# A change to a kernel

A Trainium2 kernel in Tile for eight cores. Each change is traced through the code before it is run; then its result is given, and at the end why.

## The inputs

From the reference program:

~~~python
D_MODEL = 1024
BATCH = 1
SEQ = 256
DEPTH = 2
D_MIX = D_MODEL
D_RG = D_MIX // 2
RG_BLOCKS = 8
RG_BLOCK_W = D_RG // RG_BLOCKS
CONV_W = 4
RG_C = 8.0
GLA_HEADS = 4
GLA_VD = D_MIX - D_RG
GLA_KD = GLA_VD // 2
GLA_DK = GLA_KD // GLA_HEADS
GLA_DV = GLA_VD // GLA_HEADS
GLA_RANK = 16
GLA_TAU = 16.0
GLA_CHUNK = 64
D_IN = 2 * D_RG + 2 * GLA_KD + 2 * GLA_VD + GLA_RANK
D_FF = 2816
N_EXPERTS = 8
TOP_K = 2
N_DENSE = (DEPTH + 1) // 2
N_MOE = DEPTH // 2
EPS = 1e-6
kernel_name = "hybrid_rglru_gla_moe_adaln_trunk"
_drawn_inputs = setup_float32
def setup_float32(seed: int = 0) -> dict:
    key = jax.random.key(0)
    ks = jax.random.split(key, 32)
    def nrm(k, shape, scale):
        return scale * jax.random.normal(k, shape, jnp.float32)
    a0 = jax.random.uniform(ks[13], (DEPTH, D_RG), jnp.float32, 0.9, 0.999)
    a_root = a0 ** (1.0 / RG_C)
    rg_lambda = jnp.log(a_root) - jnp.log1p(-a_root)
    return {
        "x": nrm(ks[0], (BATCH, SEQ, D_MODEL), 1.0),
        "c": nrm(ks[1], (BATCH, D_MODEL), 1.0),
        "ada_w": nrm(ks[2], (DEPTH, D_MODEL, 6 * D_MODEL), 0.5 * D_MODEL ** -0.5),
        "ada_b": nrm(ks[3], (DEPTH, 6 * D_MODEL), 0.01),
        "norm_mix_g": 1.0 + nrm(ks[4], (DEPTH, D_MODEL), 0.05),
        "norm_ffn_g": 1.0 + nrm(ks[5], (DEPTH, D_MODEL), 0.05),
        "w_in": nrm(ks[6], (DEPTH, D_MODEL, D_IN), D_MODEL ** -0.5),
        "rg_conv_w": nrm(ks[7], (DEPTH, CONV_W, D_RG), CONV_W ** -0.5),
        "rg_conv_b": nrm(ks[8], (DEPTH, D_RG), 0.01),
        "rg_wa": nrm(ks[9], (DEPTH, RG_BLOCKS, RG_BLOCK_W, RG_BLOCK_W), RG_BLOCK_W ** -0.5),
        "rg_ba": nrm(ks[10], (DEPTH, D_RG), 0.01),
        "rg_wx": nrm(ks[11], (DEPTH, RG_BLOCKS, RG_BLOCK_W, RG_BLOCK_W), RG_BLOCK_W ** -0.5),
        "rg_bx": nrm(ks[12], (DEPTH, D_RG), 0.01),
        "rg_lambda": rg_lambda,
        "gla_wg2": nrm(ks[14], (DEPTH, GLA_RANK, GLA_KD), GLA_RANK ** -0.5),
        "gla_bg": nrm(ks[15], (DEPTH, GLA_KD), 0.1),
        "gla_norm_g": 1.0 + nrm(ks[16], (DEPTH, GLA_DV), 0.05),
        "w_out": nrm(ks[17], (DEPTH, D_MIX, D_MODEL), D_MIX ** -0.5),
        "ffn_w1": nrm(ks[18], (N_DENSE, D_MODEL, D_FF), D_MODEL ** -0.5),
        "ffn_w3": nrm(ks[19], (N_DENSE, D_MODEL, D_FF), D_MODEL ** -0.5),
        "ffn_w2": nrm(ks[20], (N_DENSE, D_FF, D_MODEL), D_FF ** -0.5),
        "router_w": nrm(ks[21], (N_MOE, D_MODEL, N_EXPERTS), D_MODEL ** -0.5),
        "moe_w1": nrm(ks[22], (N_MOE, N_EXPERTS, D_MODEL, D_FF), D_MODEL ** -0.5),
        "moe_w3": nrm(ks[23], (N_MOE, N_EXPERTS, D_MODEL, D_FF), D_MODEL ** -0.5),
        "moe_w2": nrm(ks[24], (N_MOE, N_EXPERTS, D_FF, D_MODEL), D_FF ** -0.5),
        "final_g": 1.0 + nrm(ks[25], (D_MODEL,), 0.05),
    }
def setup_float32(seed=0):
    import zlib
    import numpy as np
    out = dict(_drawn_inputs(seed))
    spreads = {}
    factors = {'rg_conv_b': 4.403, 'rg_ba': 64.0, 'rg_bx': 44.518, 'gla_bg': 3.915, 'gla_norm_g': 3.926}
    for name, (base, spread) in spreads.items():
        noise = np.random.default_rng([zlib.crc32(name.encode()), seed]).standard_normal(out[name].shape)
        drawn = base * np.exp(spread * noise) if base else spread * noise
        out[name] = __import__('jax').numpy.asarray(drawn.astype(out[name].dtype))
    for name, factor in factors.items():
        out[name] = (out[name] * factor).astype(out[name].dtype)
    return out
def setup_inputs():
    return {k: jnp.asarray(v).astype(jnp.bfloat16) for k, v in setup_float32(0).items()}
~~~

## The kernel

This version passes the check below. Parts that the changes do not touch are left out, as marked.

~~~python
import ml_dtypes
import numpy as np
from concourse import mybir
import concourse.bass as bass
BF = mybir.dt.bfloat16
F32 = mybir.dt.float32
I32 = mybir.dt.int32
U8 = mybir.dt.uint8
ACT = mybir.ActivationFunctionType
ALU = mybir.AluOpType
AX = mybir.AxisListType
G8 = [list(range(8))]
ALL = ("core_a", "core_b", "hbm")
# ... lines 14 to 19 stand in the diff
        "ada_w": (None, ALL, None),
        "rg_conv_w": (None, None, ALL),
        "rg_conv_b": (None, ALL),
        "rg_wa": (None, ALL, None, None),
        "rg_ba": (None, ALL),
        "rg_wx": (None, ALL, None, None),
        "rg_bx": (None, ALL),
        "rg_lambda": (None, ALL),
        "gla_wg2": (None, None, ("core_a", "core_b")),
        "gla_bg": (None, ("core_a", "core_b")),
        "gla_norm_g": (None, "hbm"),
# ... lines 31 to 39 stand in the diff
    out = outs[0]
    V, S, T, P, SP = nc.vector, nc.scalar, nc.tensor, nc.gpsimd, nc.sync
    DATA = mybir.DependencyReason.DATA
    def after(i, j, cls=mybir.DependencyClass.NoSync):
        tc.add_manual_dep(i.ins, j.ins.name, mybir.DependencyInfo(cls, DATA), reason="order")
    def table(i):
        S.add_instruction(mybir.InstLoadActFuncSet(
            act_func_set_id=i, name=nc.get_next_instruction_name(), engine=mybir.EngineType.Activation))
    def act(o, i, func, **k):
        return S.activation(o, i, func, **k)
# ... lines 50 to 52 left out
    table(SET_LN_EXP)
    bulk = []
    hold = []
    def load(o, i, ahead=3):
        d_ = SP.dma_start(out=o, in_=i)
        if len(bulk) >= ahead:
            after(d_, bulk[-ahead], mybir.DependencyClass.Sync)
        while hold:
            after(d_, hold.pop(), mybir.DependencyClass.Sync)
        bulk.append(d_)
    jj, ii = np.meshgrid(np.arange(128), np.arange(128), indexing="ij")
    tri = (jj < ii).astype(np.float32)
    iota = np.repeat(np.arange(256, dtype=np.float32)[None, :], 128, axis=0)
# ... lines 66 to 75 stand in the diff
    colc[:64, 1], colc[64:, 1] = 1.5957691216057308, 1.0
    colc[:64, 2], colc[64:, 2] = 1.5957691216057308 * 0.044715, 0.0
    colc[:, 3] = np.float32(1.0 + 2.0 ** -23)
    idc = nc.inline_tensor(np.concatenate([np.eye(128, dtype=np.float32), colc], axis=1), "ident_cols_c")
    pid = SP.partition_id()
    head = pid // 2
    with (
        tc.sbuf_pool(name="cst", bufs=1) as cst,
        tc.sbuf_pool(name="wts", bufs=1) as wts,
        tc.sbuf_pool(name="act", bufs=1) as acp,
        tc.sbuf_pool(name="rot", bufs=2) as rot,
        tc.psum_pool(name="pers", bufs=1) as pers,
        tc.psum_pool(name="ps", bufs=4) as psp,
    ):
        def psf():
            return psp.tile([128, 512], F32, tag="ps", name="psf")
        def psb():
            return psp.tile([128, 1024], BF, tag="ps", name="psb")
        bank = [pers.tile([128, 512], F32, name=f"bank{i}") for i in range(4)]
        cT = cst.tile([128, 1], BF, name="cT")
        SP.dma_start(out=cT[:], in_=ins["c"].rearrange("o p -> p o"))
        xt = acp.tile([128, 2, 1024], BF, tag="E0", name="xt")
        SP.dma_start(out=xt[:, 0, :], in_=ins["x"][0, 0:128, :])
        adaw = [[None] * 3 for _ in range(2)]
        for l in range(2):
            for q in range(3):
                adaw[l][q] = wts.tile([128, 2048], BF, tag=f"A{l}{q}", name=f"adaw{l}{q}")
        idcol = cst.tile([128, 136], F32, name="idcol")
        idf, col = idcol[:, 0:128], idcol[:, 128:136]
        AB = cst.tile([96, 128], BF, name="AB")
        SP.dma_start(out=adaw[0][0][:], in_=ins["ada_w"][0, :, 0:2048])
        SP.dma_start(out=xt[:, 1, :], in_=ins["x"][0, 128:256, :])
        NR = cst.tile([40, 128], BF, name="NR")
        VR = cst.tile([32, 128], BF, name="VR")
        WMt = cst.tile([64, 2, 192], BF, name="WM")
        WM = [WMt[:, l] for l in range(2)]
        wg2t = cst.tile([16, 2, 64], BF, name="wg2")
        wg2 = [wg2t[:, l] for l in range(2)]
        mask = cst.tile([128, 384], U8, name="mask")
        rw = cst.tile([128, 8, 8], BF, name="rw")
        ti = cst.tile([128, 384], BF, name="ti")
        trib, iotab = ti[:, 0:128], ti[:, 128:384]
        xo = acp.tile([32, 1024], BF, tag="rc0", name="xo")
        V.memset(VR[:], 0.0)
        SP.dma_start(out=VR[6:14, 0:64], in_=ins["rg_conv_w"].rearrange("l t c -> (l t) c"))
        SP.dma_start(out=VR[0:2, 0:64], in_=ins["rg_lambda"][:, :])
        SP.dma_start(out=VR[4:6, 0:64], in_=ins["rg_conv_b"][:, :])
        SP.dma_start(out=NR[0:16, :], in_=ins["norm_mix_g"].rearrange("l (k p) -> (l k) p", p=128))
        def small_loads_a():
            P.dma_start(out=idcol[:], in_=idc[:, :])
            P.dma_start(out=AB[:], in_=ins["ada_b"].rearrange("l (j p) -> (l j) p", p=128))
            P.dma_start(out=VR[2:4, 0:64], in_=ins["rg_bx"][:, :])
            P.dma_start(out=VR[2:4, 64:128], in_=ins["rg_ba"][:, :])
            P.dma_start(out=VR[14:16, 0:64], in_=ins["gla_bg"][:, :])
            P.dma_start(out=VR[16:18, 64:128], in_=ins["gla_norm_g"][:, :])
            P.dma_start(out=WMt[:, :, 0:64], in_=ins["rg_wx"][:, 0].rearrange("l p e -> p l e"))
            P.dma_start(out=WMt[:, :, 64:128], in_=ins["rg_wa"][:, 0].rearrange("l p e -> p l e"))
            P.dma_start(out=wg2t[:], in_=ins["gla_wg2"].rearrange("l p c -> p l c"))
        def small_loads_c():
            P.dma_start(out=mask[:], in_=mskc[:, :])
            P.dma_start(out=ti[:], in_=tic[:, :])
            P.dma_start(out=NR[16:32, :], in_=ins["norm_ffn_g"].rearrange("l (k p) -> (l k) p", p=128))
            P.dma_start(out=NR[32:40, :], in_=ins["final_g"].rearrange("(k p) -> k p", p=128))
            P.dma_start(out=rw[:], in_=ins["router_w"][0].rearrange("(k p) e -> p k e", p=128))
        win, wout, wfr = [None] * 2, [None] * 2, [None] * 2
        def load_win(l):
            w = wts.tile([128, 8, 512], BF, tag=f"win{l}", name=f"win{l}")
            wf = cst.tile([128, 8, 16], BF, name=f"wf{l}")
            win[l], wfr[l] = w, wf
            src = ins["w_in"][l].rearrange("(k p) c -> p k c", p=128)
# ... lines 146 to 154 left out
            return [lambda: load(wf[:], src[:, :, 2560:2576])] + [
                lambda o=o, c0=c0, n=n: load(w[:, :, o:o + n], src[:, :, bass.ds(c0, n)]) for o, c0, n in cols]
        def load_wout(l):
            wo = wts.tile([128, 1024], BF, tag=f"wout{l}", name=f"wout{l}")
            wout[l] = wo
            return [lambda: load(wo[0:64, :], ins["w_out"][l, bass.ds(pid * 64, 64), :]),
                    lambda: load(wo[64:128, :], ins["w_out"][l, bass.ds(512 + pid * 64, 64), :])]
        for f_ in load_win(0):
            f_()
        SP.dma_start(out=xo[:], in_=ins["x"][0, bass.ds(pid * 32, 32), :])
        for q in (1, 2):
            load(adaw[0][q][:], ins["ada_w"][0, :, q * 2048:(q + 1) * 2048])
        for f_ in load_wout(0):
            f_()
        w1s = wts.tile([128, 2816], BF, tag="F1", name="w1s")
        w3s = wts.tile([128, 2816], BF, tag="F3", name="w3s")
        w2s = wts.tile([128, 3072], BF, tag="F2", name="w2s")
        w1v, w3v = (t[:].rearrange("p (k c) -> p k c", k=8) for t in (w1s, w3s))
        w2v = w2s[:].rearrange("p (m c) -> p m c", m=3)
        load(w1v, ins["ffn_w1"][0].rearrange("(k p) c -> p k c", p=128))
        load(w3v, ins["ffn_w3"][0].rearrange("(k p) c -> p k c", p=128))
# ... lines 176 to 182 stand in the diff
        todo += w1_ + load_wout(1) + [
            lambda: load(ohs[:], ohc[bass.ds(pid, 1), :, :].rearrange("o p e -> (o p) e"))]
        def loads(n, dep):
            hold.append(dep)
# ... lines 187 to 215 stand in the diff
        ones = cst.tile([128, 128], BF, name="ones")
        rx = acp.tile([64, 260], BF, name="rx")
        sT = acp.tile([128, 384], BF, name="sT")
        La = acp.tile([64, 256], F32, name="La")
        cs = cst.tile([128, 4], F32, name="cs")
        cact = cst.tile([128, 1], BF, name="cact")
        epst = cst.tile([128, 1], F32, name="epst")[:]
        mods = [cst.tile([128, 48], F32, name=f"mod{l}") for l in range(2)]
        Am = [cst.tile([128, 8], F32, name=f"Am{l}") for l in range(2)]
        Af = [cst.tile([128, 8], F32, name=f"Af{l}") for l in range(2)]
        ng = cst.tile([128, 72], F32, name="ng")
# ... lines 227 to 234 left out
        def mod_tiles(n, tag):
            mp = cst.tile([128, n], F32, name=f"mp{tag}")
            mr = cst.tile([128, 8, 48], F32, tag="mr", name=f"mr{tag}")
            return mp[:], mr[:].rearrange("p r f -> p (r f)")[:, 0:8 * n].rearrange("p (r f) -> p r f", r=8)
        def mod_mm(l, q0, q1, mp):
            n = (q1 - q0) * 16
            pm = psf()
            T.matmul(pm[:, 0:n], AB[:], id8[:, l * 48 + q0 * 16:l * 48 + q1 * 16], start=True, stop=False, skip_group_check=True)
            for q in range(q0, q1):
                for j in range(16):
                    cidx = (q - q0) * 16 + j
                    T.matmul(pm[:, cidx:cidx + 1], adaw[l][q][:, j * 128:(j + 1) * 128], cact[:], start=False, stop=True, skip_group_check=True)
            V.tensor_copy(mp, pm[:, 0:n])
        def mod_sum(l, q0, q1, mv):
            V.tensor_reduce(mods[l][:, q0 * 16:q1 * 16], mv.rearrange("p r f -> p f r"), AX.X, ALU.add)
        def mkA(dst, l, m, goff):
            V.scalar_tensor_tensor(dst[:], mods[l][:, m * 8:(m + 1) * 8], 1.0, ng[:, goff:goff + 8], ALU.add, ALU.mult)
        fold = {}
        def fold_f(l, part=None):
            if part in (None, 0):
                pw = psb()
                for k in range(8):
                    T.transpose(pw[0:16, k * 128:(k + 1) * 128], wfr[l][:, k, :], idb[:])
                fold[l] = acp.tile([16, 1024], BF, tag="rc1", name="wft")
                act(fold[l][:], pw[0:16, :], ACT.Copy)
            if part in (None, 1):
                pf = psf()
                for k in range(8):
                    T.matmul(pf[:, k * 64:(k + 1) * 64], fold[l][:, k * 128:(k + 1) * 128], wg2[l], start=True, stop=True)
                act(win[l][:, :, 0:64], pf[:].rearrange("p (k c) -> p k c", k=8), ACT.Copy)
        WT, bri, cneg = [], [], []
        sp_ = {}
        def small_a(l):
            V.tensor_copy(WM[l][:, 128:192], idf[0:64, 0:64])
            wt = cst.tile([64, 4, 192], BF, name=f"WT{l}")
            for t in range(4):
                V.tensor_scalar(wt[:, t, :], WM[l], vt[0:64, 6 + l * 4 + t:7 + l * 4 + t], None, ALU.mult)
            WT.append(wt)
            cbb = cst.tile([64, 1], BF, name=f"cbb{l}")
            V.tensor_copy(cbb[:], vt[0:64, 4 + l:5 + l])
            sp_[l] = cbb
        def small_b(l):
            cbb = sp_[l]
            y = cst.tile([64, 6], F32, name=f"sp{l}")
# ... lines 279 to 281 left out
            pb = psf()
            T.matmul(pb[:, 0:1], WM[l][:, 0:128], cbb[:], start=True, stop=True)
            b = cst.tile([128, 1], F32, name=f"bri{l}")
            V.tensor_tensor(b[:], pb[:, 0:1], vt[:, 2 + l:3 + l], ALU.add)
            bri.append(b)
            V.tensor_scalar(y[:, 3:4], vt[0:64, l:l + 1], -1.0, 0.0, ALU.mult, ALU.max)
            V.tensor_tensor(y[:, 4:5], y[:, 3:4], y[:, 2:3], ALU.add)
            cn = cst.tile([64, 2], F32, name=f"cneg{l}")
            V.tensor_scalar(cn[:, 0:1], y[:, 4:5], -8.0, None, ALU.mult)
            V.tensor_scalar(cn[:, 1:2], y[:, 4:5], -16.0, None, ALU.mult)
            cneg.append(cn)
        def warm(n, rhs=None, o=None):
            rhs = ti[:] if rhs is None else rhs
            pw_ = psf() if o is None else o
            for _ in range(n):
                T.matmul(pw_[:, 0:rhs.shape[1]], ones[:], rhs, start=True, stop=True)
        xn = acp.tile([128, 2, 1024], BF, tag="E1", name="xn")
        ssx = cst.tile([128, 8], F32, name="ssx")
# ... lines 300 to 305 left out
        V.memset(ones[:], 1.0)
        V.memset(rx[:], 0.0)
        for i in range(4):
            V.memset(bank[i][:, 256:512], 0.0)
        P.memset(La[:], 0.0)
        V.tensor_scalar(cs[:, 3:4], cT[:], -40.0, None, ALU.max)
        act(cs[:, 0:1], cs[:, 3:4], ACT.Exp, scale=-1.0)
        V.tensor_scalar(cs[:, 1:2], cs[:, 0:1], 1.0, None, ALU.add)
        V.reciprocal(cs[:, 2:3], cs[:, 1:2])
        V.tensor_mul(cact[:], cs[:, 2:3], cs[:, 3:4])
        V.tensor_copy(idb[:], idf)
        V.tensor_scalar(id8[:], idf[0:96, 0:96], 0.125, None, ALU.mult)
        def norm_x(i):
            if i == 0:
                V.scalar_tensor_tensor(xn[:, i, :], xt[:, i, :], 1.0, xt[:, i, :], ALU.mult, ALU.mult, accum_out=ssx[:, i:i + 1])
# ... lines 321 to 324 left out
        def scale_x(i):
            V.tensor_scalar(xn[:, i, :], xt[:, i, :], ssx[:, 4 + i:5 + i], None, ALU.mult)
        pks = [psb(), psb()]
        def turn_x(i):
            for k in range(8):
                T.transpose(pks[k // 4][:, (k % 4) * 256 + i * 128:(k % 4) * 256 + (i + 1) * 128], xn[:, i, k * 128:(k + 1) * 128], idb[:])
        warm(12, rhs=sT[:], o=bank[0])
# ... lines 332 to 335 left out
        with tc.collective(replica_groups=G8, shared_outs=[mv], sems=1) as cc:
# ... lines 337 to 339 left out
            pt2 = psb()
            T.transpose(pt2[:, 0:32], VR[:, :], idb[0:32, 0:32])
            T.transpose(pt2[:, 32:48], NR[0:16, :], idb[0:16, 0:16])
# ... lines 343 to 351 left out
            warm(3, rhs=sT[:], o=bank[0])
# ... lines 353 to 355 left out
        for k in (0, 4, 1, 5, 2, 3, 6, 7):
            src = pks[k // 4][:, (k % 4) * 256:(k % 4 + 1) * 256]
            if k in (0, 1, 2, 3, 7):
                V.tensor_scalar(hT[k], src, Am[0][:, k:k + 1], mods[0][:, k:k + 1], ALU.mult, ALU.add)
            else:
                act(hT[k], src, ACT.Identity, bias=mods[0][:, k:k + 1], scale=Am[0][:, k:k + 1])
        small_b(0)
        def late():
            po = psb()
            for k in range(8):
                T.transpose(po[:, k * 32:(k + 1) * 32], xo[:, k * 128:(k + 1) * 128], idb[0:32, 0:32])
            V.tensor_copy(xT[:].rearrange("p k t -> p (k t)"), po[:, 0:256])
            pt = psb()
            T.transpose(pt[:, 0:40], NR[:, :], idb[0:40, 0:40])
            V.tensor_copy(ng[:, 16:40], pt[:, 16:40])
        def b3(ap, n):
            return ap.unsqueeze(2).to_broadcast([ap.shape[0], ap.shape[1], n])
        def t256(tag, p=128, dt=F32):
            return acp.tile([128, 256 if dt == F32 else 512], dt, tag=tag, name=tag)
        def mixer(l, rhs, tok, between=None):
            w = win[l]
            z1, z3, z2, zv = bank
# ... lines 378 to 385 left out
            V.tensor_scalar(t2, z1[0:64, 0:256], bg, 0.0, ALU.add, ALU.min)
# ... lines 387 to 389 left out
            xc, gq = t256("m7"), t256("m8")
            V.tensor_tensor_scan(bs, t2, t1, 0.0, ALU.add, ALU.subtract)
# ... lines 392 to 394 left out
            P.tensor_scalar(gq[:], gq[:], col[:, 2:3], col[:, 1:2], ALU.mult, ALU.add)
            P.tensor_tensor(gq[:], gq[:], xc[:], ALU.mult)
            pri, pu = psf(), psf()
# ... lines 398 to 409 left out
            V.tensor_tensor(d.rearrange("p (c t) -> p c t", t=64), bs4, bs4[:, :, 31:32].to_broadcast([64, 4, 64]), ALU.subtract)
# ... lines 411 to 413 left out
            V.tensor_scalar(sx[:], pri[:, 0:256], bri[l][:], -40.0, ALU.add, ALU.max)
            C = acp.tile([64, 4, 4], F32, name="C")
            V.tensor_tensor(C[:], bs4[:, :, 31:32].to_broadcast([64, 4, 4]), bs4[:, :, 31].unsqueeze(1).to_broadcast([64, 4, 4]), ALU.subtract)
# ... lines 417 to 429 left out
            V.tensor_tensor(kl[:].rearrange("p c t -> p (c t)"), z2[64:128, 0:256], e2, ALU.mult)
            V.scalar_tensor_tensor(ql[:], z2[0:64, 0:256], 0.125, e1, ALU.mult, ALU.mult)
            kk = [None]
            for m, n in ((1, 2), (2, 2), (3, 4)):
                t_ = acp.tile([64, n, 64], BF, name=f"kk{m}")
                V.tensor_tensor(t_[:], kl[:, 0:n, :], C[:, m, 0:n].unsqueeze(2).to_broadcast([64, n, 64]), ALU.mult)
                kk.append(t_)
# ... lines 437 to 444 left out
            pss = psf()
# ... lines 446 to 452 left out
            if tok is None:
                pv = psb()
                for i in range(2):
                    T.transpose(pv[:, i * 128:(i + 1) * 128], vf[:, i * 128:(i + 1) * 128], idb[:])
# ... lines 457 to 460 left out
            V.scalar_tensor_tensor(y, La[:], 0.5, sx[0:64, :], ALU.mult, ALU.subtract)
            act(y, y, ACT.Exp)
            V.scalar_tensor_tensor(gq[:], gq[:], vt[:, 16 + l:17 + l], xc[:], ALU.mult, ALU.mult)
            oT = psf()
# ... lines 465 to 470 left out
            pn = psf()
            T.matmul(pn[:, 0:256], ones[:], osq[:], start=True, stop=True)
            V.scalar_tensor_tensor(y, pu[0:64, 0:256], vt[0:64, 4 + l:5 + l], y, ALU.add, ALU.mult)
            V.tensor_tensor(gq[64:128, :], oT[0:64, 0:256], gq[64:128, :], ALU.mult)
            hh = t256("m3")[0:64, :]
            V.tensor_tensor_scan(hh, a, y, 0.0, ALU.mult, ALU.add)
            rs = t256("m4")[64:128, :]
            act(rs, pn[64:128, 0:256], ACT.Ln, bias=epst[64:128, :], scale=1.0 / 128)
            act(rs, rs, ACT.Exp, scale=-0.5)
            mix = acp.tile([128, 256], BF, name="mix")
            V.tensor_tensor(mix[0:64, :], hh, gq[0:64, :], ALU.mult)
            V.tensor_tensor(mix[64:128, :], gq[64:128, :], rs, ALU.mult)
            warm(5, rhs=ti[:])
            return mix
        class Reduce:
            def __init__(self, extra=None):
                self.extra = extra
                self.snd = [rot.tile([128, 8, 4, 32], BF, name="snd") for _ in range(2)]
# ... lines 489 to 496 left out
            def put(self, g, pt_, perm=False):
                h, o = g // 2, (g % 2) * 2
                dst = self.snd[h][:, :, o:o + 2, :].rearrange("p s k t -> p k s t")
                src = pt_[:, 0:512].rearrange("p (k s t) -> p k s t", k=2, s=8)
                if g % 2 == 0:
                    V.tensor_copy(dst, src)
                else:
                    self.last = act(dst, src, ACT.Copy)
# ... lines 505 to 508 left out
            def finish(self, nwarm=0):
# ... lines 510 to 516 left out
                for h in range(2):
                    pr = psf()
                    for r in range(8):
                        T.matmul(pr[:, 0:128], idb[:], self.rcv[h][:, r, :], start=r == 0, stop=r == 7)
                    self.prs[h] = pr
        sent = []
        def residual(rd, gt, h):
            k4 = slice(h * 4, h * 4 + 4)
            tm = rot.tile([128, 4, 32], F32, name="tm")
            V.tensor_tensor(tm[:], rd.prs[h][:, 0:128].rearrange("p (k t) -> p k t", k=4), b3(gt[:, k4], 32), ALU.mult)
            V.tensor_tensor(xT[:, k4, :], xT[:, k4, :], tm[:], ALU.add)
        def resid_norm(rd, gt, A, nwarm=0):
            xs = acp.tile([128, 8, 32], BF, name="xs")
            xa = acp.tile([128, 8, 32], F32, name="xa")
            pn = psf()
            for h in range(2):
                k4 = slice(h * 4, h * 4 + 4)
                residual(rd, gt, h)
                act(xs[:, k4, :], xT[:, k4, :], ACT.Square)
                V.tensor_tensor(xa[:, k4, :], xT[:, k4, :], b3(A[:, k4], 32), ALU.mult)
            for k in range(8):
                T.matmul(pn[:, 0:32], ones[:], xs[:, k, :], start=k == 0, stop=k == 7)
            rs = rot.tile([128, 32], F32, name="rsn")
            act(rs[:], pn[:, 0:32], ACT.Ln, bias=epst, scale=1.0 / 1024)
            act(rs[:], rs[:], ACT.Exp, scale=-0.5)
            if nwarm:
                warm(nwarm)
            return xa, rs
        def mul_rs(dst, xa, rs, h):
            k4 = slice(h * 4, h * 4 + 4)
            V.tensor_tensor(dst, xa[:, k4, :], rs[:].unsqueeze(1).to_broadcast([128, 4, 32]), ALU.mult)
        def norm_gather(l, xa, rs, sh, tag, fill=None):
            ev = acp.tile([128, 2, 8, 4, 32], BF, tag=tag, name="ev")
            h = acp.tile([128, 2, 4, 32], BF, tag="hs", name="hsend")
# ... lines 551 to 558 stand in the diff
                if fill is not None:
                    fill()
                for f in range(2):
                    cc.wait_inc(cc.sems[f], inc, acquire=[o[f]])
            return lambda k: ev[:, k // 4, :, k % 4, :]
        def wout_partial(l, mix, rd):
            for g in range(4):
                pt_ = psf()
                for u in range(2):
                    k = g * 2 + u
                    T.matmul(pt_[:, u * 256:(u + 1) * 256], wout[l][:, k * 128:(k + 1) * 128], mix[:], start=True, stop=True)
                rd.put(g, pt_)
# ... lines 571 to 575 left out
        def early():
            late()
            rds.append(Reduce(ex))
# ... lines 579 to 588 left out
        xa, rs = resid_norm(rd, mods[0][:, 16:24], Af[0])
        exc = []
        def next_layer():
            fold_f(1, 0)
            exc.extend(mod_tiles(48, "c"))
            mod_mm(1, 0, 3, exc[0])
            fold_f(1, 1)
# ... lines 596 to 602 stand in the diff
                for k in range(8):
                    T.matmul(pa[0:n, j * 256:(j + 1) * 256], wv[:, k, o:o + n], evk(k), start=k == 0, stop=k == 7)
            ft = rot.tile([128, 256], F32, tag="r1k", name="ft")
            act(ft[0:n, :], pa[0:n, 0:256], ACT.Silu)
            V.tensor_tensor(fa[0:n, m, :], ft[0:n, :], pa[0:n, 256:512], ALU.mult)
        table(SET_LN_EXP)
        rd = Reduce(exc)
        rd.send_extra()
        for g in range(4):
            pt_ = psf()
            for u_ in range(2):
                kk = g * 2 + u_
                for m, n in enumerate((128, 128, 96)):
                    T.matmul(pt_[:, u_ * 256:(u_ + 1) * 256], w2v[0:n, m, kk * 128:(kk + 1) * 128], fa[0:n, m, :], start=m == 0, stop=m == 2)
            rd.put(g, pt_)
            if g % 2:
                rd.send(g // 2)
        loads(2, rd.last)
        rd.finish(5)
        mod_sum(1, 0, 3, exc[1])
        mkA(Am[1], 1, 1, 8)
        mkA(Af[1], 1, 4, 24)
# ... lines 625 to 630 stand in the diff
        P.tensor_copy(rwf[:], rw[:])
        rd = wout_partial(1, mix, rds[0])
        loads(5, rd.last)
        rd.finish(5)
# ... lines 635 to 777 stand in the diff
                rd.put(k // 2, p_)
                if k % 4 == 3:
                    rd.send(k // 4)
        for s_ in range(10):
            if s_ < 8:
                down(s_)
            if 0 <= s_ - 1 < 8:
# ... lines 785 to 790 left out
        pn = psf()
        pfn = psb()
# ... lines 793 to 795 left out
        for h in range(2):
            k4 = slice(h * 4, h * 4 + 4)
            residual(rd, gm, h)
            act(xs[:, k4, :], xT[:, k4, :], ACT.Square)
            V.tensor_tensor(xab[:, k4, :], xT[:, k4, :], b3(fg[:, k4], 32), ALU.mult)
        for k in range(4):
            T.transpose(pfn[0:32, k * 128:(k + 1) * 128], xab[:, k, :], idb[:])
        for k in range(8):
            T.matmul(pn[0:32, 0:1], xs[:, k, :], ones[:, 0:1], start=k == 0, stop=k == 7)
        for k in range(4, 8):
            T.transpose(pfn[0:32, k * 128:(k + 1) * 128], xab[:, k, :], idb[:])
        rs = rot.tile([128, 32], F32, name="rsn")[0:32, 0:1]
        act(rs, pn[0:32, 0:1], ACT.Ln, bias=epst[0:32, :], scale=1.0 / 1024)
        act(rs, rs, ACT.Exp, scale=-0.5)
        with tc.collective(replica_groups=G8, shared_outs=[fe[:, 0], fe[:, 1]], sems=2) as cc:
            for f in range(2):
                fo = acp.tile([32, 512], BF, tag=f"rc{f}", name=f"fo{f}")
                if f == 0:
                    V.tensor_scalar(fo[:], pfn[0:32, 0:512], rs, None, ALU.mult)
                else:
                    act(fo[:], pfn[0:32, 512:1024], ACT.Copy, scale=rs)
# ... lines 817 to 823 left out
~~~

## The check

Each version is built for the chip and then run in the instruction-level simulator with its race detector on. The run must end, and the outputs must be finite and agree with the reference within bounds. A version can fail by a data race, a semaphore race, a deadlock, NaN or inf, wrong values, a read of memory that it has not written, or a refusal by the build. The simulator fills memory that was never written with NaN and refuses most reads of bytes that still belong to an earlier tile. Tile gives a tile its slot at its first write; tiles of one tag take their slots in the order in which the code first writes them, while other ready work may be reordered; a deadlock over slots is found when the kernel is built.

## Change 1, to the kernel above

~~~diff
--- before.py
+++ after.py
@@ -14,6 +14,9 @@
 EPS = 1e-6
 SET_LN_EXP = 6
 SET_SILU = 18
+NE = 4
+FE = 704
+MT = [(o, 128) for o in range(0, 640, 128)] + [(576, 64)]
 def input_shard_spec():
     return {
         "c": (None, ALL),
@@ -31,9 +34,9 @@
         "ffn_w1": (None, None, ALL),
         "ffn_w3": (None, None, ALL),
         "ffn_w2": (None, ALL, None),
-        "moe_w1": (None, ("core_a", "core_b"), None, "hbm"),
-        "moe_w3": (None, ("core_a", "core_b"), None, "hbm"),
-        "moe_w2": (None, ("core_a", "core_b"), "hbm", None),
+        "moe_w1": (None, "core_a", None, ("core_b", "hbm")),
+        "moe_w3": (None, "core_a", None, ("core_b", "hbm")),
+        "moe_w2": (None, "core_a", ("core_b", "hbm"), None),
     }
 def kernel(tc, ins, outs):
     nc = tc.nc
@@ -66,10 +69,10 @@
     tic = nc.inline_tensor(np.concatenate([tri, iota], axis=1).astype(ml_dtypes.bfloat16), "tri_iota_c")
     low = (jj <= ii).astype(np.uint8)
     mskc = nc.inline_tensor(np.concatenate([low, np.ones((128, 128), np.uint8), low], axis=1), "mask_c")
-    oh = np.zeros((8, 128, 16), np.float32)
+    oh = np.zeros((8, 128, NE * 8), np.float32)
     for p in range(8):
-        for e in range(2):
-            oh[p, :, e * 8 + 2 * (p // 2) + e] = 1.0
+        for e in range(NE):
+            oh[p, :, e * 8 + NE * (p // 4) + e] = 1.0
     ohc = nc.inline_tensor(oh, "onehot_c")
     colc = np.zeros((128, 8), np.float32)
     colc[:64, 0], colc[64:, 0] = -8.0, -40.0
@@ -176,7 +179,7 @@
         load(w2v[:, 0:2, :], ins["ffn_w2"][0, 0:256, :].rearrange("(m p) c -> p m c", p=128))
         load(w2v[0:96, 2, :], ins["ffn_w2"][0, 256:352, :])
         load(adaw[1][0][:], ins["ada_w"][1, :, 0:2048])
-        ohs = cst.tile([128, 16], F32, name="ohs")
+        ohs = cst.tile([128, NE * 8], F32, name="ohs")
         w1_ = load_win(1)
         todo = [w1_.pop(0)]
         todo += [lambda q=q: load(adaw[1][q][:], ins["ada_w"][1, :, q * 2048:(q + 1) * 2048]) for q in (1, 2)]
@@ -187,29 +190,41 @@
             for _ in range(min(n, len(todo))):
                 todo.pop(0)()
             hold.clear()
-        mw1 = [[None] * 8 for _ in range(2)]
-        mw3 = [[None] * 8 for _ in range(2)]
-        mw2 = [None] * 22
-        def load_moe13(e, k):
-            for nm, d in (("moe_w1", mw1), ("moe_w3", mw3)):
-                t = wts.tile([128, 1408], BF, name=f"{nm}{e}{k}")
-                d[e][k] = t[:]
-                todo.append(lambda t=t, nm=nm: load(t[:], ins[nm][0, e, k * 128:(k + 1) * 128, :]))
-        for e in range(2):
-            for k in range(8):
-                load_moe13(e, k)
-        def load_moe2(u0, n, tag, width):
-            t = wts.tile([128, width], BF, tag=tag, name=f"mw2_{u0}")
+        mw1 = [[None] * 8 for _ in range(NE)]
+        mw3 = [[None] * 8 for _ in range(NE)]
+        mw2 = [[None] * len(MT) for _ in range(NE)]
+        def load_moe13(e, kp):
+            t = wts.tile([128, 4 * FE], BF, name=f"mw13_{e}{kp}")
+            for i, (nm, d) in enumerate((("moe_w1", mw1), ("moe_w3", mw3))):
+                for u in range(2):
+                    d[e][2 * kp + u] = t[:, (2 * i + u) * FE:(2 * i + u + 1) * FE]
+                src = ins[nm][0, e, kp * 256:(kp + 1) * 256, :].rearrange("(k p) c -> p k c", p=128)
+                dst = t[:, 2 * i * FE:(2 * i + 2) * FE].rearrange("p (k c) -> p k c", k=2)
+                todo.append(lambda dst=dst, src=src: load(dst, src))
+        for e in range(NE):
+            for kp in range(4):
+                load_moe13(e, kp)
+        def load_moe2(parts, tag, width):
+            t = wts.tile([128, width], BF, tag=tag, name=f"mw2_{tag}")
+            n = sum(p_[2] for p_ in parts)
             v = t[:, 0:n * 1024].rearrange("p (m c) -> p m c", c=1024)
-            for i in range(n):
-                mw2[u0 + i] = v[:, i, :]
-            spans = [(max(u0, 11 * e), min(u0 + n, 11 * e + 11), e) for e in range(2)]
+            jobs = []
+            u = 0
+            for e, m0, cnt_ in parts:
+                for i in range(cnt_):
+                    mw2[e][m0 + i] = v[:, u + i, :]
+                full = [m for m in range(m0, m0 + cnt_) if MT[m][1] == 128]
+                if full:
+                    jobs.append((v[:, u:u + len(full)], e, full[0] * 128, len(full), 128))
+                if len(full) < cnt_:
+                    jobs.append((v[64:128, u + cnt_ - 1:u + cnt_], e, 640, 1, 64))
+                    P.memset(v[0:64, u + cnt_ - 1, :], 0.0)
+                u += cnt_
             def go(h):
                 c = slice(h * 256, h * 256 + 256)
-                for a0, a1, e in spans:
-                    if a1 > a0:
-                        src = ins["moe_w2"][0, e, (a0 - 11 * e) * 128:(a1 - 11 * e) * 128, c]
-                        load(v[:, a0 - u0:a1 - u0, c], src.rearrange("(m p) c -> p m c", p=128))
+                for dst, e, r0, n_, w_ in jobs:
+                    src = ins["moe_w2"][0, e, r0:r0 + n_ * w_, c]
+                    load(dst[:, :, c], src.rearrange("(m p) c -> p m c", p=w_), 8)
             return go
         idb = cst.tile([128, 128], BF, name="idb")
         id8 = cst.tile([96, 96], BF, name="id8")
@@ -551,8 +566,9 @@
             o = [ev[:, f].rearrange("p r k t -> p r (k t)") for f in range(2)]
             with tc.collective(replica_groups=G8, shared_outs=o, sems=2) as cc:
                 for f in range(2):
+                    mul_rs(xa[:, f * 4:f * 4 + 4, :], xa, rs, f)
+                for f in range(2):
                     k4 = slice(f * 4, f * 4 + 4)
-                    mul_rs(xa[:, k4, :], xa, rs, f)
                     sent.append(V.tensor_tensor(h[:, f], xa[:, k4, :], b3(sh[:, k4], 32), ALU.add))
                     inc = cc.remote_dma_broadcast_einops(
                         o[f], h[:, f].rearrange("p k t -> p (k t)"), remote_sem=cc.sems[f], repeat="R p f -> S p R f")
@@ -596,7 +612,7 @@
             table(SET_SILU)
         evk = norm_gather(0, xa, rs, mods[0][:, 24:32], "E0", next_layer)
         loads(13, sent[-1])
-        fa = acp.tile([128, 3, 256], BF, name="fa")
+        fa = acp.tile([128, 3, 256], BF, tag="fa", name="fa")
         for m, (o, n) in enumerate(((0, 128), (128, 128), (256, 96))):
             pa = psf()
             for j, wv in enumerate((w1v, w3v)):
@@ -625,6 +641,10 @@
         xa, rs = resid_norm(rd, mods[0][:, 40:48], Am[1])
         evk1 = norm_gather(1, xa, rs, mods[1][:, 0:8], "E1", lambda: warm(10))
         loads(11, sent[-1])
+        goes = [load_moe2([(0, 0, 4)], "win0", 4096), load_moe2([(0, 4, 2)], "A00", 2048)]
+        for i, tag in enumerate(("A01", "A02", "A10", "A11", "A12", "F1", "F3")):
+            goes.append(load_moe2([(1 + i // 3, i % 3 * 2, 2)], tag, {"F": 2816, "A": 2048}[tag[0]]))
+        goes += [load_moe2([(3, 2, 3)], "F2", 3072), load_moe2([(3, 5, 1)], "w2x", 1024)]
         rds = []
         mix = mixer(1, evk1, None, lambda: rds.append(Reduce()))
         rwf = cst.tile([128, 8, 8], F32, name="rwf")
@@ -635,143 +655,160 @@
         xa, rs = resid_norm(rd, mods[1][:, 16:24], Af[1], 4)
         h2b = acp.tile([128, 8, 32], BF, tag="hs", name="h2b")
         pl = psf()
-        pt_ = psb()
+        pth = [psb(), psb()]
         hg = [acp.tile([128, 2, 512 + 8 * f], BF, tag=f"E{2 * f}", name=f"hg{f}") for f in range(2)]
         pay = [acp.tile([32, 512 + 8 * f], BF, tag=f"rc{f}", name=f"pay{f}") for f in range(2)]
         lg = acp.tile([32, 64], F32, name="lg")
         with tc.collective(replica_groups=G8, shared_outs=[t[:] for t in hg], sems=2) as cc:
             for f in range(2):
+                mul_rs(xa[:, f * 4:f * 4 + 4, :], xa, rs, f)
+            for f in range(2):
                 k4 = slice(f * 4, f * 4 + 4)
-                mul_rs(xa[:, k4, :], xa, rs, f)
                 V.tensor_tensor(xa[:, k4, :], xa[:, k4, :], b3(mods[1][:, 24 + f * 4:28 + f * 4], 32), ALU.add)
-            P.tensor_copy(h2b[:, 0:4, :], xa[:, 0:4, :])
-            act(h2b[:, 4:8, :], xa[:, 4:8, :], ACT.Copy)
-            for k in range(4):
-                T.matmul(pl[0:32, 0:8], xa[:, k, :], rwf[:, k, :], start=k == 0, stop=False)
-            for k in range(4, 8):
-                T.matmul(pl[0:32, 0:8], xa[:, k, :], rwf[:, k, :], start=False, stop=k == 7)
-            for k in range(4):
-                T.transpose(pt_[0:32, k * 128:(k + 1) * 128], h2b[:, k, :], idb[:])
-            for k in range(4, 8):
-                T.transpose(pt_[0:32, k * 128:(k + 1) * 128], h2b[:, k, :], idb[:])
+                act(h2b[:, k4, :], xa[:, k4, :], ACT.Copy)
+                for k in range(f * 4, f * 4 + 4):
+                    T.matmul(pl[0:32, 0:8], xa[:, k, :], rwf[:, k, :], start=k == 0, stop=k == 7)
+            for k in range(8):
+                T.transpose(pth[k // 4][0:32, (k % 4) * 128:(k % 4 + 1) * 128], h2b[:, k, :], idb[:])
             V.max(lg[:, 8:16], pl[0:32, 0:8])
             V.tensor_scalar(lg[:, 16:17], lg[:, 8:9], -1.0, None, ALU.mult)
-            act(pay[0][:], pt_[0:32, 0:512], ACT.Copy)
             act(lg[:, 24:32], pl[0:32, 0:8], ACT.Exp, bias=lg[:, 16:17])
+            act(pay[0][:], pth[0][0:32, 0:512], ACT.Copy)
             inc = [cc.remote_dma_broadcast_einops(
                 hg[0][:], pay[0][:], remote_sem=cc.sems[0], repeat="R (a j) f -> S (R a) j f", sizes={"j": 2})]
-            V.tensor_copy(pay[1][:, 0:512], pt_[0:32, 512:1024])
+            table(SET_SILU)
             V.scalar_tensor_tensor(lg[:, 32:40], pl[0:32, 0:8], lg[:, 9:10], lg[:, 24:32], ALU.is_ge, ALU.mult, accum_out=lg[:, 18:19])
+            V.tensor_copy(pay[1][:, 0:512], pth[1][0:32, 0:512])
             V.reciprocal(lg[:, 19:20], lg[:, 18:19])
             i_pay = V.tensor_scalar(pay[1][:, 512:520], lg[:, 32:40], lg[:, 19:20], None, ALU.mult)
-            table(SET_SILU)
             inc.append(cc.remote_dma_broadcast_einops(
                 hg[1][:], pay[1][:], remote_sem=cc.sems[1], repeat="R (a j) f -> S (R a) j f", sizes={"j": 2}))
             warm(8)
             for f in range(2):
                 cc.wait_inc(cc.sems[f], inc[f], acquire=[hg[f][:]])
-        gs = acp.tile([128, 2, 2, 8], F32, name="gs")
-        i_gs = V.tensor_tensor(gs[:], hg[1][:, :, 512:520].unsqueeze(2).to_broadcast([128, 2, 2, 8]),
-                               ohs[:].rearrange("p (e f) -> p e f", e=2).unsqueeze(1).to_broadcast([128, 2, 2, 8]), ALU.mult)
+        gs = acp.tile([128, 2, NE, 8], F32, name="gs")
+        for j in range(2):
+            V.tensor_tensor(gs[:, j], hg[1][:, j, 512:520].unsqueeze(1).to_broadcast([128, NE, 8]),
+                            ohs[:].rearrange("p (e f) -> p e f", e=NE), ALU.mult)
         loads(99, i_pay)
-        goes = [load_moe2(0, 4, "win0", 4096)]
-        for i in range(6):
-            goes.append(load_moe2(4 + 2 * i, 2, f"A{i // 3}{i % 3}", 2048))
-        for i, (tag, n) in enumerate((("F1", 2816), ("F3", 2816), ("F2", 3072))):
-            goes.append(load_moe2(16 + 2 * i, 2, tag, n))
         for h in range(4):
             for go in goes:
                 go(h)
-        gt = acp.tile([128, 2, 2], F32, name="gt")
+        gt = acp.tile([128, 2, NE], F32, name="gt")
         V.tensor_reduce(gt[:], gs[:], AX.X, ALU.add)
-        selb = acp.tile([128, 2, 2], BF, name="selb")
+        selb = acp.tile([128, 2, NE], BF, name="selb")
         V.tensor_scalar(selb[:], gt[:], 0.0, None, ALU.is_gt)
-        sel = acp.tile([128, 2, 2], F32, name="sel")
+        sel = acp.tile([128, 2, NE], F32, name="sel")
         V.tensor_scalar(sel[:], gt[:], 0.0, None, ALU.is_gt)
         pp = psf()
-        T.matmul(pp[:, 4:6], ones[:], selb[:, 0, :], start=True, stop=False, skip_group_check=True)
-        T.matmul(pp[:, 4:6], ones[:], selb[:, 1, :], start=False, stop=True, skip_group_check=True)
-        T.matmul(pp[:, 0:2], trib, selb[:, 0, :], start=False, stop=True, skip_group_check=True)
-        T.matmul(pp[:, 2:4], ones[:], selb[:, 0, :], start=False, stop=False, skip_group_check=True)
-        T.matmul(pp[:, 2:4], trib, selb[:, 1, :], start=False, stop=True, skip_group_check=True)
-        cnt = acp.tile([1, 4], I32, name="cnt")
-        V.tensor_scalar(cnt[:, 0:2], pp[0:1, 4:6], 1.0, None, ALU.max)
-        pos = acp.tile([128, 2, 2], F32, name="pos")
-        V.tensor_copy(pos[:].rearrange("p a b -> p (a b)"), pp[:, 0:4])
+        c0 = slice(2 * NE, 3 * NE)
+        T.matmul(pp[:, c0], ones[:], selb[:, 0, :], start=True, stop=False, skip_group_check=True)
+        T.matmul(pp[:, c0], ones[:], selb[:, 1, :], start=False, stop=True, skip_group_check=True)
+        T.matmul(pp[:, 0:NE], trib, selb[:, 0, :], start=False, stop=True, skip_group_check=True)
+        T.matmul(pp[:, NE:2 * NE], ones[:], selb[:, 0, :], start=False, stop=False, skip_group_check=True)
+        T.matmul(pp[:, NE:2 * NE], trib, selb[:, 1, :], start=False, stop=True, skip_group_check=True)
+        cnt = acp.tile([1, 2], I32, name="cnt")
+        V.tensor_scalar(cnt[:, 0:1], pp[0:1, 2 * NE:2 * NE + 1], 1.0, None, ALU.max)
+        pos = acp.tile([128, 2, NE], F32, name="pos")
+        V.tensor_copy(pos[:].rearrange("p a b -> p (a b)"), pp[:, 0:2 * NE])
         G = wts.tile([128, 2, 2, 256], BF, tag="wout0", name="G")
-        for e in range(2):
+        Gw = wts.tile([128, 2, 2, 256], BF, tag="wout1", name="Gw")
+        GT = acp.tile([128, 8, 256], BF, tag="E1", name="GT")
+        def one_hots(e):
             for j in range(2):
-                V.tensor_scalar(G[:, j, e, :], iotab, pos[:, j, e:e + 1], sel[:, j, e:e + 1], ALU.is_equal, ALU.mult)
-        cntf = acp.tile([1, 2], F32, name="cntf")
-        V.tensor_scalar(cntf[:], pp[0:1, 4:6], 128.5, 255.0, ALU.is_gt, ALU.mult)
-        V.tensor_scalar(cnt[:, 2:4], cntf[:], 1.0, None, ALU.add)
-        sr = [T.shape_register(e) for e in range(4)]
-        def count(i):
-            n = T.value_load(cnt[0:1, i:i + 1], min_val=1, max_val=256)
-            T.move_shape([sr[i]], [[(1, n)]])
-        for e in range(2):
-            count(e)
+                V.tensor_scalar(G[:, e % 2, j, :], iotab, pos[:, j, e:e + 1], sel[:, j, e:e + 1], ALU.is_equal, ALU.mult)
+            for j in range(2):
+                P.tensor_scalar(Gw[:, e % 2, j, :], iotab, pos[:, j, e:e + 1], gt[:, j, e:e + 1], ALU.is_equal, ALU.mult)
+        one_hots(0)
+        cntf = acp.tile([1, 2 * NE], F32, name="cntf")
+        V.tensor_scalar(cntf[:, 0:NE], pp[0:1, c0], 1.0, -1.0, ALU.max, ALU.add)
+        V.scalar_tensor_tensor(cntf[:, NE:NE + 1], cntf[:, 2:3], 256.0, cntf[:, 1:2], ALU.mult, ALU.add)
+        V.scalar_tensor_tensor(cnt[:, 1:2], cntf[:, 3:4], 65536.0, cntf[:, NE:NE + 1], ALU.mult, ALU.add)
+        sr = [T.shape_register(e) for e in range(2 * NE)]
         def dmm(e, o, lhsT, rhs, **k):
             T.matmul(o.shape_from_register(sr[e]), lhsT, rhs.shape_from_register(sr[e]), **k)
-        xg = [acp.tile([128, 512], BF, tag=f"m{k}", name=f"xg{k}") for k in range(8)]
-        for k in range(8):
-            b = bank[k % 4]
-            for e in range(2):
-                for j in range(2):
-                    dmm(e, b[:, e * 256:(e + 1) * 256], hg[k // 4][:, j, (k % 4) * 128:(k % 4 + 1) * 128], G[:, j, e, :], start=j == 0, stop=j == 1)
-            if k % 2 == 0:
-                V.tensor_copy(xg[k][:], b[:])
-            else:
-                act(xg[k][:], b[:], ACT.Copy)
-        Gw = wts.tile([128, 2, 2, 256], BF, tag="wout1", name="Gw")
-        for e in range(2):
-            for j in range(2):
-                P.tensor_scalar(Gw[:, j, e, :], iotab, pos[:, j, e:e + 1], gt[:, j, e:e + 1], ALU.is_equal, ALU.mult)
-        GT = acp.tile([128, 8, 256], BF, tag="E1", name="GT")
-        ma_ = wts.tile([128, 8, 2, 256], BF, tag="win1", name="ma")
-        ma = [ma_[:, m] for m in range(8)] + [acp.tile([128, 2, 256], BF, tag=f"m{m}", name=f"ma{m}")[:] for m in (8, 9, 10)]
+        xg = {}
+        turns = iter(range(10 ** 6))
+        def next_bank():
+            return bank[next(turns) % 4]
+        def gather(e):
+            for kp in range(4):
+                b = next_bank()
+                for u in range(2):
+                    k = kp * 2 + u
+                    for j in range(2):
+                        dmm(e, b[:, u * 256:(u + 1) * 256], hg[k // 4][:, j, (k % 4) * 128:(k % 4 + 1) * 128], G[:, e % 2, j, :], start=j == 0, stop=j == 1)
+                xg[e, kp] = acp.tile([128, 512], BF, tag=f"m{e % 2 * 4 + kp}", name=f"xg{e}{kp}")
+                if kp % 2 == 0:
+                    act(xg[e, kp][:], b[:], ACT.Copy)
+                else:
+                    V.tensor_copy(xg[e, kp][:], b[:])
+        n0 = T.value_load(cnt[0:1, 0:1], min_val=1, max_val=256)
+        T.move_shape([sr[0]], [[(1, n0)]])
+        gather(0)
+        nw = T.value_load(cnt[0:1, 1:2], min_val=0, max_val=2 ** 24 - 1)
+        ns = [n0, nw % 256 + 1, nw // 256 % 256 + 1, nw // 65536 + 1]
+        for e in range(1, NE):
+            T.move_shape([sr[e]], [[(1, ns[e])]])
+        for e in range(NE):
+            T.move_shape([sr[NE + e]], [[(1, (ns[e] + 127) // 256 * 255 + 1)]])
+        ma_ = wts.tile([128, 16, 256], BF, tag="win1", name="ma")
+        mas = [ma_[:, i] for i in range(16)]
+        for tag in ("m8", "m9", "m10", "fa"):
+            t = acp.tile([128, 3 if tag == "fa" else 2, 256], BF, tag=tag, name=f"ma_{tag}")
+            mas += [t[:, 0], t[:, 1]]
         it = 0
-        for e in range(2):
-            count(2 + e)
-            for m in range(11):
-                b = bank[it % 4]
-                it += 1
+        for e in range(NE):
+            for m, (mo, mw) in enumerate(MT):
+                b = next_bank()
                 for j, w in enumerate((mw1, mw3)):
                     for k in range(8):
-                        dmm(e, b[:, j * 256:(j + 1) * 256], w[e][k][:, m * 128:(m + 1) * 128], xg[k][:, e * 256:(e + 1) * 256], start=k == 0, stop=k == 7)
+                        dmm(e, b[:, j * 256:(j + 1) * 256], w[e][k][:, mo:mo + 128], xg[e, k // 2][:, (k % 2) * 256:(k % 2 + 1) * 256], start=k == 0, stop=k == 7)
                 ft = rot.tile([128, 256], F32, tag="r1k", name="ft")
                 act(ft[:], b[:, 0:256], ACT.Silu)
-                V.tensor_tensor(ma[m][:, e, :], ft[:], b[:, 256:512], ALU.mult)
-            pg = psb()
-            for s in range(2):
-                for j in range(2):
-                    T.transpose(pg[:, s * 256 + j * 128:s * 256 + (j + 1) * 128], Gw[:, j, e, s * 128:(s + 1) * 128], idb[:])
-            V.tensor_copy(GT[:, e * 2:e * 2 + 2, :].rearrange("p s (a j) -> p s j a", j=2),
-                          pg[:, 0:512].rearrange("p (s j a) -> p s j a", s=2, j=2))
+                V.tensor_tensor(mas[it], ft[:], b[:, 256:512], ALU.mult)
+                it += 1
+                if e + 1 < NE and m == 0:
+                    one_hots(e + 1)
+                if e + 1 < NE and m == 2:
+                    gather(e + 1)
+                if m == 3:
+                    pg = psb()
+                    for s in range(2):
+                        for j in range(2):
+                            T.transpose(pg[:, s * 256 + j * 128:s * 256 + (j + 1) * 128], Gw[:, e % 2, j, s * 128:(s + 1) * 128], idb[:])
+                    V.tensor_copy(GT[:, e * 2:e * 2 + 2, :].rearrange("p s (a j) -> p s j a", j=2),
+                                  pg[:, 0:512].rearrange("p (s j a) -> p s j a", s=2, j=2))
         table(SET_LN_EXP)
         rd = Reduce()
-        ys_, py_, y_, pts = {}, {}, {}, {}
+        ys_, y_, pts = {}, {}, {}
         def down(k):
-            b = bank[k % 4]
-            for e in range(2):
-                for m in range(11):
-                    dmm(e, b[:, e * 256:(e + 1) * 256], mw2[e * 11 + m][:, k * 128:(k + 1) * 128], ma[m][:, e, :], start=m == 0, stop=m == 10)
-            y_[k] = rot.tile([128, 512], BF, tag="r1k", name="y")
-            act(y_[k][:], b[:], ACT.Copy)
+            for g in range(2):
+                b = bank[(2 * k + g) % 4]
+                for i in range(2):
+                    e = 2 * g + i
+                    for m, (mo, mw) in enumerate(MT):
+                        dmm(e, b[:, i * 256:(i + 1) * 256], mw2[e][m][:, k * 128:(k + 1) * 128], mas[e * len(MT) + m], start=m == 0, stop=m == len(MT) - 1)
+                y_[k, g] = acp.tile([128, 512], BF, tag=f"m{k % 2 * 2 + g}", name="y")
+                if k == 7 and g == 1:
+                    V.tensor_copy(y_[k, g][:], b[:])
+                else:
+                    act(y_[k, g][:], b[:], ACT.Copy)
         def turn(k):
             py = psb()
-            for s in range(4):
-                T.transpose(py[:, s * 128:(s + 1) * 128], y_[k][:, s * 128:(s + 1) * 128], idb[:])
-            ys_[k] = rot.tile([128, 512], BF, name="ys")
-            V.tensor_copy(ys_[k][:], py[:, 0:512])
+            for g in range(2):
+                for s in range(4):
+                    T.transpose(py[:, (g * 4 + s) * 128:(g * 4 + s + 1) * 128], y_[k, g][:, s * 128:(s + 1) * 128], idb[:])
+                ys_[k, g] = acp.tile([128, 512], BF, tag=f"m{4 + k % 2 * 2 + g}", name="ys")
+                V.tensor_copy(ys_[k, g][:], py[:, g * 512:(g + 1) * 512])
         def scatter(k):
             if k % 2 == 0:
                 pts[k // 2] = psf()
             p_ = pts[k // 2]
-            for n, s in enumerate((0, 2, 1, 3)):
-                o_, l_ = p_[:, (k % 2) * 256:(k % 2 + 1) * 256], ys_[k][:, s * 128:(s + 1) * 128]
+            for n, s in enumerate((0, 2, 4, 6, 1, 3, 5, 7)):
+                o_, l_ = p_[:, (k % 2) * 256:(k % 2 + 1) * 256], ys_[k, s // 4][:, s % 4 * 128:(s % 4 + 1) * 128]
                 if s % 2:
-                    dmm(2 + s // 2, o_, l_, GT[:, s, :], start=False, stop=n == 3)
+                    dmm(NE + s // 2, o_, l_, GT[:, s, :], start=False, stop=n == 7)
                 else:
                     T.matmul(o_, l_, GT[:, s, :], start=n == 0, stop=False)
             if k % 2:
~~~

### Trace

1. The hunks in order.
 - Constants NE=4, FE=704 and MT; weight shards for `moe_w1/w3/w2`; the one-hot constant and `ohs`, now 32 wide.
 - Loaders: 16 `mw13_*` tiles; `load_moe2` with parts, a Pool memset and a half-height load.
 - `norm_gather`: both `mul_rs` come first. `fa` gets a tag.
 - `goes` is built before `mixer(1)`, on tags win0, A00..A12, F1, F3, F2 and the new w2x.
 - Router: two `psb` tiles, `h2b` on ScalarE, the table load moved.
 - Counts packed into `cnt[1,2]`, eight shape registers, per-expert `one_hots` and `gather`, `mas` of 24 slices.
 - `down`, `turn` and `scatter` over two expert pairs, with tags m0..m7.

2. Shards. Before, `("core_a","core_b")` gave two experts at `2 * (p // 2)`, so each axis halves and core_a is p//4. Now core_a alone gives 4 experts at `NE * (p // 4) + e`. The hidden width is 2816/4 = 704 = FE. Two expert groups times four slices are eight partial sums, one per core, and `Reduce` adds eight. The split is consistent.

3. MT is 0,128,256,384,512 (128 each) and (576,64). Does the last tile count columns 576..639 twice? Up-projection slices `mo:mo + 128`, 576..703, inside 704. Its rows 0..63 repeat 576..639, but `P.memset(v[0:64, u + cnt_ - 1, :], 0.0)` zeroes those w2 rows, and `v[64:128, ...]` loads rows 640..703 with p=64. Products of finite values with zero vanish, so each hidden unit counts once.

4. `load_moe13`: kp=0 fills elements 0..1407 with w1 rows 0..255 as k=0,1 and 1408..2815 with w3. kp=3 gives k=6,7 from rows 768..1023. `d[e][2 * kp + u]` matches. Loads number 4·4·2 = 32, as before, so the `loads(n, ...)` counts keep their meaning.

5. `goes`: win0 holds (0,0..3), 4096 wide; A00 holds (0,4..5). For i=0: A01 (1,0..1); i=2: A10 (1,4..5); i=5: F1 (2,4..5); i=6: F3 (3,0..1); F2 (3,2..4) is 3072; w2x is (3,5). All 24 blocks are set once. For w2x, `full` is empty and only the 64-row job stays. `go` covers columns 0..1023 in four quarters.

6. Does an early memset take a slot still in use? Memsets hit A00, A10, F1 and w2x. adaw[0][0] belongs to layer 0's modulation; `mod_mm(1, 0, 3, ...)` reads adaw[1] inside `next_layer`; `w1v` is read in the dense block. All precede `goes`, so the memsets wait only on earlier work. The memset and the loads touch disjoint partitions, 0..63 and 64..127. Several disjoint first-region writes into one new tile already occur among the four quarters of a load, and Tile tracks the release for them. No cycle appears.

7. Router: `pl`, `pth[0]`, `pth[1]` and the tile of `warm(8)` are four tiles on four `ps` slots; earlier ones have readers behind them. `pl` has one group, start at k=0, stop at k=7. Moving `h2b` to ScalarE is legal. `table(SET_SILU)` follows Exp in code; only Copy and Silu come next on ScalarE until `table(SET_LN_EXP)`. `i_gs` is gone, and no printed line uses it.

8. `pp`: columns 8..11 start with the flag, clearing the bank's bits; 0..3 and 4..7 then overwrite first and add after. The Trainium skill, on its PSUM page, states that a write without `first_mm` overwrites where the bit is clear, so positions hold.

9. Packing: c = max(count,1)−1, at most 255. `cntf[NE]` = 256·c2+c1, `cnt[1]` = 65536·c3 + that, at most 2^24−1, exact in fp32. Unpacking gives c1+1, c2+1, c3+1. For half registers `(ns + 127) // 256 * 255 + 1`: ns=1 → 1, 128 → 1, 129 → 256, 256 → 256. This is the old 128.5 threshold. `cnt` columns 0 and 1 are both written before their loads.

10. Eight shape registers instead of four: is there a limit? The Trainium skill does not say, and no printed line bounds it. Every register is moved before its first dmm: sr[0] before `gather(0)`, the rest after it and before the loop. `//` on a runtime value already stands in `pid // 2`.

11. Rings. `one_hots(1)` runs at e=0,m=0 into G slot 1. `one_hots(2)` at e=1,m=0 overwrites slot 0, whose gather and Gw transposes (e=0,m=3) are earlier. xg tags: e=0 m0..m3, e=1 m4..m7, e=2 m0..m3 written at e=1,m=2, after expert 0's last read; e=3 on m4..m7 at e=2,m=2. In code order each old reader precedes the new first write.

12. Stale columns. dmm writes only n columns, yet copies read whole banks. Is anything unwritten? `V.memset(bank[i][:, 256:512], 0.0)` covers the upper halves and the mixer's z banks use the lower halves, and two gather pairs cover each bank with at least one column. `mas` = silu times up over finite stale values stays finite. Later dmm uses n columns; in scatter, unused slots meet zero GT rows. Every start overwrites, so stale values do not accumulate.

13. `mas`: 16 on win1 plus 2 each on m8, m9, m10, fa = 24 = 4·6, with `mas[e * len(MT) + m]` equal to the running `it`. fa is three wide as in layer 0, so its slot fits.

14. Tail. y(0) takes m0,m1; y(1) m2,m3; y(2) m0 again after turn(0), issued at s_=1. ys(0) takes m4,m5; ys(2) reuses them after scatter(0). The calls at s_−1 and s_−2 are partly left out. s = 4g + local names expert s//2, matching `GT[:, e * 2:e * 2 + 2]`. Order 0,2,4,6,1,3,5,7 starts full width and stops at n=7. `py` uses 8·128 = 1024 columns; VectorE reading half 0 while TensorE writes half 1 of that bank is serialized by Tile's same-bank tracking.

15. Space: `mw13` is 16·5632 = 90112 bytes, as 32·2816 before. w2x adds 2048, the dropped `ys` rotation frees 2·1024; small tiles add a few hundred bytes. The total cannot be formed, and growth is small.

16. Weighed: no fault follows from a printed line. The riskiest new access is the overlapped last hidden tile, closed by the memset of rows 0..63. The register count and small space growth stay as doubts. The forecast is a pass.

Verdict before the run: it passes the check (chance of passing: 80 in 100).

### Result

The version passed the check.

## Why change 1 passed

A near version read memory that it had not written, or went out of bounds:

~~~text
concourse.bass_interp.WorkerFailure: Worker process crashed during simulation: 1 (exit code 1), 2 (exit code 1), 3 (exit code 1), 4 (exit code 1), 5 (exit code 1), 6 (exit code 1), 7 (exit code 1), 8 (exit code 1)
Worker 1 raised RuntimeError: Attempt to read data for psum tensor psf_1356 (id: 70) accessed memory that's potentially conflicting with
- psf_1128 (line 94, id: 59)
- psf_1155 (line 94, id: 62)
- psb_1195 (line 96, 
~~~

From that version to this one:

~~~diff
--- before.py
+++ after.py
@@ -729,7 +729,10 @@
             T.matmul(o.shape_from_register(sr[e]), lhsT, rhs.shape_from_register(sr[e]), **k)
         xg = {}
+        turns = iter(range(10 ** 6))
+        def next_bank():
+            return bank[next(turns) % 4]
         def gather(e):
             for kp in range(4):
-                b = psf()
+                b = next_bank()
                 for u in range(2):
                     k = kp * 2 + u
@@ -758,5 +761,5 @@
         for e in range(NE):
             for m, (mo, mw) in enumerate(MT):
-                b = bank[it % 4]
+                b = next_bank()
                 for j, w in enumerate((mw1, mw3)):
                     for k in range(8):
~~~

The place most likely to break is `gather`. `dmm` writes only the columns that `sr[e]` names, but `act(xg[e, kp][:], b[:], ACT.Copy)` and `V.tensor_copy(xg[e, kp][:], b[:])` read all 512. The line that keeps this right is `b = next_bank()`. It returns one of four persistent `bank` tiles, whose columns 256..511 were zeroed by `V.memset(bank[i][:, 256:512], 0.0)`. The lines that write columns 0..255 in the mixer are left out. A short count therefore reads stale but finite values of the same tile, and later `dmm` calls use only n columns, or zero rows of `GT` cancel them in `scatter`.

In the near version this line was `b = psf()`, a fresh tile in one of four rotating slots. The columns that `dmm` skipped still belonged to earlier tiles. Its message says so: a read of `psf_1356` touches memory "potentially conflicting with" `psf_1128`, `psf_1155` and `psb_1195`. The message does not name the instruction, but `b = psf()` in `gather` is the only `psf` call that the diff removes, and the two whole-bank copies are the only readers of that tile. The rule, stated with the check, is that the simulator refuses most reads of bytes that still belong to an earlier tile.

On a chip. No chip run of this version is shown, and a pass in the simulator leaves that open.

The trace in hindsight. The forecast was right. Step 12 decided it: it asked whether whole-bank copies read unwritten columns and answered with the persistent banks and their memset. It did not say that a rotating tile would be refused, which the near run shows. Its clause on the lower halves rests on left-out mixer lines, and step 14's order of `turn` and `scatter` on left-out loop lines. The result settles step 10's doubt about eight shape registers and step 15's about space, for this build and simulator. The numbers recount: 24 slices of `mas`, 90112 bytes of `mw13`, 32 expert loads, and half registers of 1 or 256. Step 6's disjoint partitions hold only for the half-height loads: the full-height loads into A00, A10 and F1 cover partitions 0..127 and are kept apart from the memset by their columns.

To carry over. When a matmul with a register-held column count is followed by a copy of the whole PSUM tile, check that the skipped columns belong to that same tile and were written earlier; a fresh tile from a rotating pool does not give this.
